# A change to a kernel

A Trainium2 kernel in raw Bass. Each change is traced through the code before it is run; then its result is given, and at the end why.

## The inputs

From the reference program:

~~~python
D_MODEL = 2048
BATCH = 1
SEQ = 256
DEPTH = 1
MIX_WIDTH = D_MODEL
DIFF_WIDTH = MIX_WIDTH // 2
MLA_WIDTH = MIX_WIDTH - DIFF_WIDTH
DIFF_HEAD_DIM = 64
DIFF_V_DIM = 2 * DIFF_HEAD_DIM
DIFF_HEADS = DIFF_WIDTH // DIFF_V_DIM
DIFF_ROT_DIM = DIFF_HEAD_DIM // 4
ROPE_THETA = 500000.0
LAMBDA_INIT_STD = 0.1
MLA_V_DIM = 128
MLA_HEADS = MLA_WIDTH // MLA_V_DIM
MLA_NOPE_DIM = 128
MLA_ROPE_DIM = 64
MLA_ROPE_THETA = 10000.0
Q_LORA_RANK = D_MODEL // 4
KV_LORA_RANK = D_MODEL // 8
D_FF = 4 * D_MODEL
Q_BLOCK = 128
NORM_EPS = 1e-6
N_MOD = 6
DIFF_Q_COLS = DIFF_HEADS * 2 * DIFF_HEAD_DIM
DIFF_K_COLS = DIFF_HEADS * 2 * DIFF_HEAD_DIM
DIFF_V_COLS = DIFF_HEADS * DIFF_V_DIM
IN_COLS = DIFF_Q_COLS + DIFF_K_COLS + DIFF_V_COLS + Q_LORA_RANK + KV_LORA_RANK + MLA_ROPE_DIM
HEAD_DIM = 128
MOBA_HEADS = 8
MOBA_BLOCK = 256
MOBA_TOPK = 3
DSA_HEADS = 8
IDX_HEADS = 16
IDX_DIM = 64
DSA_TOPK_MAX = 256
D_FF_2 = 4 * D_MODEL
ROPE_THETA_2 = 10000.0
Q_CHUNK = 32
RMS_EPS = 1e-6
def setup_inputs(seed=0):
    out = dict(first_inputs(seed))
    for name, value in second_inputs(seed + 1).items():
        if name != "x":
            out[name + "_2"] = value
    return out
def setup_inputs(seed=0):
    import zlib
    import numpy as np
    out = dict(_drawn_inputs(seed))
    spreads = {}
    factors = {'g_norm_mix': 5.476,
     'lambda_q1': 3.966,
     'lambda_k1': 5.527,
     'lambda_q2': 8.0,
     'lambda_k2': 8.0,
     'g_diff_sub': 4.765,
     'g_q_a': 8.0,
     'g_kv_a': 6.742,
     'g_norm_ffn': 2.827,
     'g_pre_mix_2': 2.905,
     'g_post_mix_2': 16.339,
     'g_pre_ffn_2': 49.662,
     'g_post_ffn_2': 89.151}
    for name, (base, spread) in spreads.items():
        noise = np.random.default_rng([zlib.crc32(name.encode()), seed]).standard_normal(out[name].shape)
        drawn = base * np.exp(spread * noise) if base else spread * noise
        out[name] = __import__('jax').numpy.asarray(drawn.astype(out[name].dtype))
    for name, factor in factors.items():
        out[name] = (out[name] * factor).astype(out[name].dtype)
    return out
~~~

## The kernel

This version passes the check below. Parts that the changes do not touch are left out, as marked.

~~~python
from contextlib import ExitStack
import numpy as np
import concourse.bass as bass
from concourse import mybir
ALU = mybir.AluOpType
ACT = mybir.ActivationFunctionType
AX = mybir.AxisListType
F32 = mybir.dt.float32
F32R = mybir.dt.float32r
I32 = mybir.dt.int32
P = 128
D = 2048
S = 256
QT = S // P
KT = D // P
EPS = 1e-6
HEADS = 8
# ... lines 18 to 30 left out
CK = 2
NC = 512
CHUNK = CK * NC
FULL, HALF = KT // CK, KT // CK // 2
RAW, SPLIT = 4, 4
# ... lines 36 to 41 stand in the diff
              ("qb", 4, 4 * (Q_RANK // P // CK)), ("kvb", 4, 4), ("out1", 8, 4 * FULL), ("ff1", 8 * QUARTERS, 8 * FULL * QUARTERS),
# ... lines 43 to 45 left out
    first, chunk, group = {}, 0, 0
    for name, groups, chunks in phases:
        first[name] = (chunk, group)
        chunk, group = chunk + chunks, group + groups
# ... lines 50 to 52 left out
    def turn(dim, half, width=P):
        m = np.zeros((P, P), np.float32)
        for j in range(P):
            r = j % dim
            if r < half:
                m[j + half, j] = -1.0
            elif r < 2 * half:
                m[j - half, j] = 1.0
        return m
# ... lines 62 to 73 left out
    rows = lambda m: np.concatenate([m[t * P:(t + 1) * P] for t in range(QT)], 1)
# ... lines 75 to 80 left out
    at, n = {}, 0
    for name, m in parts:
        at[name] = (n, n + m.shape[1])
# ... lines 84 to 89 left out
VEC, _n = {}, 0
for _rows in VEC_ROWS:
    for _name, _k in _rows:
        VEC[_name] = _n
        _n += _k
VECS = _n
# ... lines 96 to 98 left out
def build(nc, A, out, at):
    first = plan()
# ... lines 101 to 104 left out
    w_ada = [flat("w_ada"), flat("w_ada_2")]
# ... lines 106 to 109 left out
    with ctx:
        def sb(name, shape, dt=F32):
            return ctx.enter_context(nc.sbuf_tensor(name, shape, dt))
        def sem(name):
            return ctx.enter_context(nc.semaphore(name))
        xT = sb("xT", [P, KT, S])
        acts = sb("acts", [P, KT, 2 * S], F32R)
        sb("weights_shift", [P, 16])
        raw = [sb(f"raw{i}", [P, CHUNK]) for i in range(RAW)]
        hi = [sb(f"hi{i}", [P, CHUNK], F32R) for i in range(SPLIT)]
        lo = [sb(f"lo{i}", [P, CHUNK], F32R) for i in range(SPLIT)]
        ada_ring = [sb(f"ada_ring{i}", [P, D // ADA]) for i in range(ADA)]
        cross = sb("cross", [P, 4, S])
        consts = sb("consts_sb", [P, at["inv_d"][1]])
        vecs = sb("vecs", [P, VECS])
        mods = sb("mods", [P, 2 * N_MOD * KT])
        silu = sb("silu", [P, 3 * KT])
        cols = sb("cols", [P, 8, KT])
# ... lines 128 to 130 left out
        tables = sb("tables", [P, 4, S])
        wi = sb("wi", [P, QT, IDX_HEADS])
        top8 = sb("top8", [P, QT, 8])
        work = sb("work", [P, 7, 4 * S])
        with nc.sbuf_tensor("proj", [P, 56, S], F32) as proj:
# ... lines 136 to 138 left out
        ps = ctx.enter_context(nc.psum_tensor("ps", [P, 8, 512], F32))
        def const(name):
            a, b = at[name]
            return consts[:, a:b]
        ident, ones = const("ident"), const("ones")
# ... lines 144 to 146 left out
        ada_acc = lambda a: work[:, 2 * a:2 * a + 2, :].rearrange("p a n -> p (a n)")
        rstd = work[:, 6, 0:S]
        rstd2 = work[:, 6, S:2 * S]
# ... lines 150 to 157 stand in the diff
        stat_rows = work[:, 6, S:2 * S]
        head_root, head_mean, head_tmp = (work[:, 6, k * HEADS * QT:(k + 1) * HEADS * QT] for k in range(3))
# ... lines 160 to 163 left out
        pos_f = cross[0:1, 1, :]
# ... lines 165 to 170 stand in the diff
        start_ring = [proj[:, 16 + 8 * k:24 + 8 * k, :].rearrange("p t n -> p (t n)") for k in range(START)]
        DQ, DK, DV, QL, KL, KPE, VM, QN, QR, KN = 0, 8, 16, 24, 28, 52, 24, 32, 40, 44
        MQ, MK, MV, SQ, SK, SV, QI = 0, 8, 16, 24, 32, 40, 48
        GATE = (48, 52, 8, 12, 16, 20, 32, 36)
        vtok = lambda tile: proj[:, tile:tile + 8, :].rearrange("p (t a) n -> p t (a n)", t=QT)
# ... lines 176 to 181 left out
        hi_ready, lo_ready, weights_used = sem("hi_ready"), sem("lo_ready"), sem("weights_used")
# ... lines 183 to 185 left out
        ada_used, acc_cleared, seg_reduced, mod_ready = (sem(n) for n in ("ada_used", "acc_cleared", "seg_reduced", "mod_ready"))
        wide_ready, rows_summed, rows_copied = sem("wide_ready"), sem("rows_summed"), sem("rows_copied")
        SUMMED = {seg: k + 1 for k, seg in enumerate((4, 5, 6, 7, 8, 9, 10, 11))}
# ... lines 189 to 192 left out
        SUM_ROWS = {seg: v if seg in (9, 10, 11) else v.rearrange("p a n -> p (a n)") for seg, v in SUM_ROWS.items()}
# ... lines 194 to 200 stand in the diff
            sem(n) for n in ("pos_ready", "pos_spread", "pos_copied", "pool_step", "angle_ready", "sin_ready"))
        x_turned, x_ready = sem("x_turned"), sem("x_ready")
        dve_link = sem("dve_link")
# ... lines 204 to 209 stand in the diff
        x_updated = sem("x_updated")
        shift_step, shift_roped = sem("shift_step"), sem("shift_roped")
        turned, rope_step, roped, scored, masked, row_max, neg_max, exp_done, inv_sum, second_scaled, probs_ready = (
            sem(n) for n in ("turned", "rope_step", "roped", "scored", "masked", "row_max", "neg_max", "exp_done",
                             "inv_sum", "second_scaled", "probs_ready"))
        p_turned, pT_ready, pv_done, o_stored = (sem(n) for n in ("p_turned", "pT_ready", "pv_done", "o_stored"))
        dn_sq, dn_sum, dn_diagonal, dn_spread, dn_normed, dn_hi = (
            sem(n) for n in ("dn_sq", "dn_sum", "dn_diagonal", "dn_spread", "dn_normed", "dn_hi"))
        o_hi, o_split = sem("o_hi"), sem("o_split")
        wi_turned, wi_copied, ix_scored, ix_relu, ix_summed = (
# ... lines 220 to 225 stand in the diff
        KINDS = {"diff": (0, 4), "mla": (4, 2), "moba": (6, 2), "dsa": (8, 2)}
# ... lines 227 to 254 left out
        for name, tiles in NORMS:
            adds0[name] = count
# ... lines 257 to 262 stand in the diff
        for name, tiles in NORMS:
# ... lines 264 to 272 left out
        def _(sp):
# ... lines 274 to 283 left out
            for k, name in enumerate(("lambda_q1", "lambda_k1", "lambda_q2", "lambda_k2")):
# ... lines 285 to 315 stand in the diff
                    sp.wait_ge(ada_used, ADA * (4 * KT - 1))
                elif m < 4:
                    sp.wait_ge(scored, 8)
                elif m < 6:
                    sp.wait_ge(pv_done, 4)
# ... lines 321 to 324 left out
            def slot(n, width=NC):
                return raw[n % RAW][:, 0:CK * width].rearrange("p (t n) -> p t n", n=width)
            def groups(n0, d, w, col, per, t0=0):
                for u in range(2):
                    for c in range(per):
                        n = n0 + u * per + c
                        chunk(n, d, (slot(n), w[:, bass.ds(t0 + CK * c, CK), bass.ds(col + u * NC, NC)]))
            def loop(phase, w, col, pairs, per=FULL):
                n0 = first[phase][0]
# ... lines 334 to 341 stand in the diff
                chunk(n, 0, (slot(n), w[:, CK * c:CK * c + CK, 6 * NC:7 * NC]))
            for c in range(FULL):
                n = first["kvlat"][0] + c
                rows = w[:, CK * c:CK * c + CK, 7 * NC:7 * NC + 320]
# ... lines 346 to 392 left out
        def _(pool):
# ... lines 394 to 405 left out
            def link(ins):
                step[0] += 1
                ins.then_inc(pool_step, 1)
                pool.wait_ge(pool_step, step[0])
# ... lines 410 to 433 left out
# ... lines 434 to 440 stand in the diff
                    nc.gpsimd.memset(y[:, :, :], 0.0).then_inc(y_cleared, 1)
# ... lines 442 to 448 stand in the diff
        def _(act):
            def split_chunk(n, d=0):
                if n >= END:
                    return
                act.wait_ge(raw_landed[n % RAW], landed(n) + d * (16 // RAW))
                if n >= SPLIT:
                    act.wait_ge(weights_used, n - SPLIT + 1 + d)
                nc.scalar.activation(hi[n % SPLIT][:, :], raw[n % RAW][:, :], ACT.Copy).then_inc(hi_ready, 1)
            def group(n, g, per=FULL, d=0, dg=0, kind="plain", up=0, dup=0, tile=None, batches={}, after={}):
# ... lines 458 to 513 left out
            def norm_split(name, tile0=0, shift=None, tmp=norm_tmp):
                for q, (a, b) in enumerate(pieces_of(name)):
                    act.wait_ge(normed, split0[name] + q + 1)
                    if shift is None:
                        nc.scalar.activation(acts[:, tile0 + a:tile0 + b, 0:S], tmp[:, a:b, :], ACT.Copy).then_inc(n_hi, 1)
                    else:
                        for t in range(a, b):
                            last = nc.scalar.activation(acts[:, tile0 + t, 0:S], norm_tmp[:, t, :], ACT.Identity,
                                                        bias=mods[:, shift * KT + t:shift * KT + t + 1])
                        last.then_inc(n_hi, 1)
# ... lines 524 to 528 left out
            for t in range(QT):
                for q in range(4):
                    act.wait_ge(x_turned, 4 * t + q + 1)
                    nc.scalar.activation(xT[:, 4 * q:4 * q + 4, t * P:(t + 1) * P],
                                         ps[:, 4 * t + q, :].rearrange("p (j n) -> p j n", n=P), ACT.Copy).then_inc(x_ready, 1)
# ... lines 534 to 555 stand in the diff
# ... lines 556 to 567 left out
            def diff_step(i, extra={}):
                def at_1():
                    if i > 0:
                        diff_store(i - 1)
                    diff_exp(i, 0)
                hooks = {1: at_1, 4: lambda: diff_exp(i, 1), 5: lambda: diff_pT_copy(i, 0), 7: lambda: diff_pT_copy(i, 1)}
                hooks.update(extra)
                return hooks
            def copy_sums(*segs):
                for seg in segs:
                    act.wait_ge(rows_summed, SUMMED[seg])
                    nc.scalar.activation(SUM_ROWS[seg], ps[:, SUM_BANK[seg], :], ACT.Copy).then_inc(rows_copied, 1)
            def query_latent():
# ... lines 581 to 588 stand in the diff
# ... lines 589 to 661 left out
# ... lines 662 to 668 stand in the diff
# ... lines 669 to 686 left out
            feed_forward("ff1", 0, "final", xT)
# ... lines 688 to 694 stand in the diff
# ... lines 695 to 726 left out
            for q in range(4):
                act.wait_ge(x_updated, 4 + q + 1)
# ... lines 729 to 735 stand in the diff
# ... lines 736 to 741 left out
        def _(dve):
            links = [0]
            V = nc.vector
            def link(ins):
                links[0] += 1
                ins.then_inc(dve_link, 1)
                dve.wait_ge(dve_link, links[0])
            def split_chunk(n, d=0):
                if n >= END:
                    return
                dve.wait_ge(hi_ready, n + 1 + d)
                V.tensor_tensor(lo[n % SPLIT][:, :], raw[n % RAW][:, :], hi[n % SPLIT][:, :].bitcast(F32), ALU.subtract)\
                    .then_inc(lo_ready, 1)
            def ada(u, n, place, d=0, dcol=None):
# ... lines 756 to 759 left out
                dve.wait_ge(ada_used, ADA * (n - 1) + u + 1 + d * ADA)
# ... lines 761 to 779 stand in the diff
                    split_chunk(n + c + SPLIT, d)
# ... lines 781 to 790 left out
            def plain(dst):
                def run(left):
                    V.tensor_copy(dst, left).then_inc(group_out, 1)
                return run
            def values(dst):
                def run(left):
                    V.tensor_copy(dst, left.rearrange("p (t j) n -> p t (j n)", t=QT)).then_inc(group_out, 1)
                return run
# ... lines 799 to 889 left out
            def scale_cols(k, g, seg):
                link(V.scalar_tensor_tensor(cols[:, k, :], mods[:, seg * KT:(seg + 1) * KT], 1.0, vecs[:, VEC[g]:VEC[g] + KT],
                                            ALU.add, ALU.mult))
                return lambda t: cols[:, k, t:t + 1]
# ... lines 894 to 896 left out
            def rope(x, cos, sin, bank=4):
                k, n = ropes[0], x.shape[1]
                ropes[0] += 1
                rot = ps[:, bank:bank + (n + 1) // 2, :].rearrange("p b (j n) -> p (b j) n", n=S)[:, 0:n, :]
                dve.wait_ge(turned, k + 1)
                V.tensor_tensor(cross[:, 0:n, :], rot, spread(sin, n), ALU.mult).then_inc(rope_step, 1)
                V.tensor_tensor(x, x, spread(cos, n), ALU.mult).then_inc(rope_step, 1)
                dve.wait_ge(rope_step, 2 * k + 2)
                V.tensor_tensor(x, x, cross[:, 0:n, :], ALU.add).then_inc(roped, 1)
                dve.wait_ge(roped, k + 1)
# ... lines 907 to 941 left out
# ... lines 942 to 957 stand in the diff
# ... lines 958 to 974 left out
            def diff_step(i, extra={}):
                def at_3():
                    if 3 in extra:
                        extra[3]()
                    diff_max(i, 1)
                hooks = {c: f for c, f in extra.items() if c != 3}
                hooks.update({0: lambda: diff_max(i, 0), 2: lambda: diff_probs(i, 0), 3: at_3, 5: lambda: diff_probs(i, 1)})
                return hooks
            def rope_keys(h):
                return lambda: rope(proj[:, DK + 4 + 2 * h:DK + 6 + 2 * h, :], cos_d, sin_d, 7)
# ... lines 985 to 992 stand in the diff
            group(*first["kvlat"], tiles=3, out=kv_latent, after=diff_step(3, {
# ... lines 994 to 1115 left out
                mla_max(1, 0)
# ... lines 1117 to 1123 stand in the diff
            for p, (g, q, c) in enumerate(OUT1):
# ... lines 1125 to 1129 left out
                if p == out1_last[g]:
                    dve.wait_ge(weights_used, n0 + p + 1)
                    residual(range(4 * q, 4 * q + 4), 2)(out_banks(g0 + g))
# ... lines 1133 to 1139 stand in the diff
                with dve.Fori(0, 2) as i:
# ... lines 1141 to 1161 left out
            def middle_segments():
# ... lines 1163 to 1169 stand in the diff
                V.memset(pair_wide[:, :, 0:16], 1.0)
# ... lines 1171 to 1292 left out
            squared_groups("o2", "post", 0, lambda q: [(10 * KT + 8 + (0, 3, 5)[q] + k, 4, 0) for k in range((3, 2, 2)[q])] if q < 3 else (),
                           lambda q: plain(y[:, 4 * q:4 * q + 4, :]), output_after)
# ... lines 1295 to 1301 stand in the diff
            spread_root(tok(0))
            dve.wait_ge(rs_spread, spreads[0])
            norm_split("preffn", xT, scale, lambda t: mod(9, t), ps[:, 5, S:2 * S])
            dve.wait_ge(acts_ready, split_done["preffn"])
# ... lines 1306 to 1311 left out
# ... lines 1312 to 1318 stand in the diff
# ... lines 1319 to 1326 left out
        def _(pe):
# ... lines 1328 to 1331 left out
            def product(h, l, right, out, start, stop):
                M(out, h, right[:, 0:S], start=start, stop=False)
                M(out, h, right[:, S:2 * S], start=False, stop=False)
                return M(out, l, right[:, 0:S], start=False, stop=stop)
            def group(n, g, per=FULL, d=0, dg=0, src=acts, tile0=0, width=NC, places=(0, 1, 2, 3), fresh=None, middle=None, batches={},
# ... lines 1337 to 1339 left out
                for c in range(per):
# ... lines 1341 to 1352 left out
                    last.then_inc(weights_used, 1)
                    if middle is not None and c == MIDDLE:
                        middle()
                    if c in batches:
# ... lines 1357 to 1364 stand in the diff
                for t in range(QT):
# ... lines 1366 to 1370 left out
            def value_group(n, g, middle=None, batches={}, pairs=False, after={}):
                free(g)
                for c in range(FULL):
# ... lines 1374 to 1380 left out
                    last.then_inc(weights_used, 1)
                    if middle is not None and c == MIDDLE:
                        middle()
                    if c in batches:
# ... lines 1385 to 1392 stand in the diff
                    for u in range(2):
                        group(n0 + u * per, g0 + u, per, i * (2 * per), i * 2, tile0=tile0, fresh=fresh if u == 0 else None)
            turns = [0]
            def turn(matrix, x, g, bank=4):
                k, n = turns[0], x.shape[1]
                turns[0] += 1
                if k > 0:
                    pe.wait_ge(roped, k)
                pe.wait_ge(group_out, g + 1)
                for b in range(0, n, 2):
# ... lines 1403 to 1423 stand in the diff
                    last.then_inc(seg_reduced, 1)
            def spread_sum(name, bank=4):
                tiles = norm_tiles[name]
                if tiles > 4:
                    pe.wait_ge(sq_added, adds0[name] + tiles // 4 - 1)
                else:
                    pe.wait_ge(sq_ready, piece0[name] + 1)
                tiles = min(tiles, 4)
                for j in range(tiles):
                    last = M(ps[:, bank, 0:S], ones, sq_sum[:, j, :], start=j == 0, stop=j == tiles - 1)
                last.then_inc(sum_spread, 1)
# ... lines 1435 to 1449 left out
            for t in range(QT):
                for q in range(4):
                    for j in range(4):
                        last = nc.tensor.transpose(ps[:, 4 * t + q, j * P:(j + 1) * P], xtok()[:, t, (4 * q + j) * P:(4 * q + j + 1) * P], ident)
# ... lines 1454 to 1490 stand in the diff
# ... lines 1491 to 1531 left out
# ... lines 1532 to 1552 stand in the diff
                    pe.wait_ge(dn_sq, h + 1)
                    for c in range(HEADS * QT // 2):
                        at = h * HEADS * QT // 2 + c
                        last = M(ps[:, 4, at:at + 1], work[:, h, c * P:(c + 1) * P], ones[:, 0:1], start=True, stop=True)
                last.then_inc(dn_sum, 1)
            def rows_3():
# ... lines 1559 to 1565 stand in the diff
# ... lines 1566 to 1571 left out
                group(n0 + 2 * u, g0 + u, 2, tile0=8, width=384, places=(0, 1, 2), fresh={0: (acts_ready, split0["qlat"] + 1)} if u == 0 else None,
                      after={c: hooks[2 * u + c] for c in range(2) if 2 * u + c in hooks})
# ... lines 1574 to 1669 left out
            def step_scores(i, t):
                if i == 0:
# ... lines 1672 to 1682 stand in the diff
# ... lines 1683 to 1823 left out
    table, at = constants()
# ... lines 1825 to 1833 left out
~~~

## The check

Each version is built for the chip and then run in the instruction-level simulator with its race detector on. The run must end, and the outputs must be finite and agree with the reference within bounds. A version can fail by a data race, a semaphore race, a deadlock, NaN or inf, wrong values, a read of memory that it has not written, or a refusal by the build. The simulator fills memory that was never written with NaN and refuses most reads of bytes that still belong to an earlier tile.

## Change 1, to the kernel above

~~~diff
--- before.py
+++ after.py
@@ -36,6 +36,9 @@
 MIDDLE = 4
 START = 4
 ADA = 2
+OPEN = 3
+BLOCKS = 4
+PAIRS = 3
 N_MOD = 6
 def plan():
     phases = [("qk1", 4, 4 * FULL), ("v1", 2, 2 * FULL), ("qlat", 1, FULL), ("kvlat", 1, FULL),
@@ -150,8 +153,10 @@
         root_tmp = work[:, 6, 2 * S:3 * S]
         silu_wide = work[:, 2, 0:32 * KT].rearrange("p (k n) -> p k n", n=32)
         mod_rows = work[:, 2, NC:2 * NC]
+        block_rows = [work[:, 3, 0:NC], mod_rows]
         diff_pT = work[:, 5, :].rearrange("p (k j n) -> p k j n", k=QT, j=2)
-        pair_tiles = [[ada_ring[0][:, :], ada_ring[1][:, :]], [work[:, 0, :], work[:, 1, :]]]
+        pair_tiles = [[ada_ring[0][:, :], ada_ring[1][:, :]], [work[:, 0, :], work[:, 1, :]],
+                      [proj[:, 36 + 4 * u:40 + 4 * u, :].rearrange("p t n -> p (t n)") for u in range(2)]]
         tok = lambda k: work[:, 6, QT * k:QT * k + QT]
         diagonal = work[:, 6, 2 * S:3 * S].rearrange("p (t n) -> p t n", t=QT)
         pair_wide = work[:, 2, 0:32 * KT].rearrange("p (k n) -> p k n", n=32)
@@ -165,6 +170,7 @@
         pos = work[:, 4, 0:S]
         ang = [work[:, 4, (1 + k) * S:(2 + k) * S] for k in range(3)]
         norm_tmp, kv_norm_tmp = proj[:, 32:48, :], proj[:, 30:32, :]
+        block_tmp = [proj[:, 48 + 4 * i:52 + 4 * i, :] for i in range(2)]
         sq_sum, sq_piece = proj[:, 48:52, :], [proj[:, 52:56, :], cross]
         stat_piece = [sq_sum, cross[:, :, :], sq_piece[0], sq_sum]
         stat_cols = ps[:, 4, S:S + 2 * QT]
@@ -194,7 +200,7 @@
         scale_tiles = ([ada_ring[u][:, :] for u in range(2)]
                       + [proj[:, 8 + 4 * k:12 + 4 * k, :].rearrange("p t n -> p (t n)") for k in range(4)])
         scale_landed = [sem(f"scale_landed{i}") for i in range(6)]
-        pair_landed = [sem(f"pair_landed{i}") for i in range(2)]
+        pair_landed = [sem(f"pair_landed{i}") for i in range(PAIRS)]
         vecs_turned, vecs_ready, silu_exp = (sem(n) for n in ("vecs_turned", "vecs_ready", "silu_exp"))
         lam_exp_in, lam_exp, lam_row, lam_spread, lam_ready = (sem(n) for n in ("lam_exp_in", "lam_exp", "lam_row", "lam_spread", "lam_ready"))
         pos_ready, pos_spread, pos_copied, pool_step, angle_ready, sin_ready = (
@@ -204,6 +210,7 @@
         sq_ready, sq_added, sum_spread, normed, n_hi, acts_ready = (
             sem(n) for n in ("sq_ready", "sq_added", "sum_spread", "normed", "n_hi", "acts_ready"))
         mean_ready, root_taken = sem("mean_ready"), sem("root_taken")
+        rows_block, turned_block, mods_block = sem("rows_block"), sem("turned_block"), sem("mods_block")
         y_cleared = sem("y_cleared")
         stat_copied = sem("stat_copied")
         stat_ready, stat_read, rs_diagonal, rs_spread = (sem(n) for n in ("stat_ready", "stat_read", "rs_diagonal", "rs_spread"))
@@ -220,6 +227,10 @@
             sem(n) for n in ("wi_turned", "wi_copied", "ix_scored", "ix_relu", "ix_summed"))
         y_turned, y_copied = sem("y_turned"), sem("y_copied")
         PARTS = {first[p][0] + c: k for p, k in (("kvlat", 2), ("qb", 4), ("ki2", 2)) for c in range(FULL)}
+        FIRST = OPEN * FULL
+        PER_BLOCK = FIRST // BLOCKS
+        block_chunks = [(c, g) for c in range(FULL // BLOCKS) for g in range(OPEN)]
+        pair_after = {FIRST + 5 * p // 4: p for p in range(2 * KT)}
         def landed(n):
             return 16 * sum(PARTS.get(m, 1) for m in range(n % RAW, n + 1, RAW))
         PLACE = (0, 2, 1, 3)
@@ -257,6 +268,8 @@
             count += {"mix": 3}.get(name, 0)
         def pieces_of(name):
             tiles = norm_tiles[name]
+            if name == "mix":
+                return [(t, t + 2) for t in range(0, KT, 2)]
             return [(0, 2), (2, 4), (4, 8), (8, 12), (12, 16)] if tiles == KT else [(0, tiles)]
         norm_tiles = dict(NORMS)
         split0, count = {}, 0
@@ -285,31 +298,27 @@
                 load(lam_rows[0:1, k * DIFF_DH:(k + 1) * DIFF_DH], A[name])
             load(pos_i, A["positions"])
             sp.dma_start(xtok(), A["x"][0].rearrange("(t p) d -> p t d", p=P)).then_inc(x_landed, 16)
-            def start_tile(u, n, seg, row):
-                if n is not None:
-                    sp.wait_ge(ada_used, n)
-                sp.dma_start(start_ring[u], w_ada[0][row, seg * D:(seg + 1) * D]).then_inc(start_landed[u], 16)
-            for u in range(START):
-                start_tile(u, None, 0, slice(u * P, (u + 1) * P))
-            for s in range(2):
-                with sp.Fori(0, KT // START - (s == 0)) as i:
-                    for u in range(START):
-                        k = START * (s == 0) + u
-                        start_tile(u, i * (START * ADA) + ADA * (KT * s + k - START + 1), s, bass.ds(i * (START * P) + k * P, P))
+            def start_tile(n):
+                b, s, m = n // 8, 1 - n % 8 // 4, n % 4
+                if n >= START:
+                    sp.wait_ge(ada_used, ADA * (n - START + 1))
+                rows = w_ada[0][4 * P * m:4 * P * (m + 1), s * D + b * NC:s * D + (b + 1) * NC]
+                sp.dma_start(start_ring[n % START].rearrange("p (t n) -> p t n", n=NC), rows.rearrange("(t p) n -> p t n", p=P))\
+                    .then_inc(start_landed[n % START], 16)
             def chunk(n, d, *parts):
+                if n in pair_after:
+                    ada_pair(pair_after[n])
                 if n >= RAW:
                     sp.wait_ge(lo_ready, n - RAW + 1 + d)
                 for dst, src in parts:
                     sp.dma_start(dst, src).then_inc(raw_landed[n % RAW], 16)
-                if n % 2 and 0 <= (n - 3) // 2 < 2 * KT:
-                    ada_pair((n - 3) // 2)
             def ada_pair(p):
-                if p >= 2:
-                    sp.wait_ge(ada_used, ADA * (2 * KT + p - 1))
+                if p >= PAIRS - 1:
+                    sp.wait_ge(ada_used, ADA * (2 * KT + p - PAIRS + 1))
                 seg, k, half = 2 + p // KT, p % KT, D // ADA
                 for u in range(2):
-                    sp.dma_start(pair_tiles[p % 2][u], w_ada[0][k * P:(k + 1) * P, seg * D + u * half:seg * D + (u + 1) * half])\
-                        .then_inc(pair_landed[p % 2], 16)
+                    sp.dma_start(pair_tiles[p % PAIRS][u], w_ada[0][k * P:(k + 1) * P, seg * D + u * half:seg * D + (u + 1) * half])\
+                        .then_inc(pair_landed[p % PAIRS], 16)
             def scale_half(m):
                 k, u, half = m // 2, m % 2, D // ADA
                 if m < 2:
@@ -334,8 +343,17 @@
                 with sp.Fori(0, pairs) as i:
                     groups(n0, i * (2 * per), w, i * (2 * NC) + col, per)
             w = tiled["w_in"]
-            for pair in range(2):
-                groups(2 * FULL * pair, 0, w, 2 * pair * NC, FULL)
+            for b in range(BLOCKS):
+                for n in range(8 * b + (2 if b else 0), 8 * b + 8):
+                    start_tile(n)
+                for j, (c, g) in enumerate(block_chunks):
+                    n, k = PER_BLOCK * b + j, 4 * b + CK * c
+                    if j >= RAW and b + 1 < BLOCKS:
+                        start_tile(8 * (b + 1) + j - RAW)
+                    chunk(n, 0, (slot(n), w[:, k:k + CK, g * NC:(g + 1) * NC]))
+            for c in range(FULL):
+                n = FIRST + c
+                chunk(n, 0, (slot(n), w[:, CK * c:CK * c + CK, OPEN * NC:(OPEN + 1) * NC]))
             groups(first["v1"][0], 0, w, 4 * NC, FULL)
             for c in range(FULL):
                 n = first["qlat"][0] + c
@@ -434,7 +452,7 @@
             nc.gpsimd.memset(ang[2], 0.0).then_inc(angle_ready, 1)
             for s in range(5, 2 * N_MOD):
                 if s == 5:
-                    pool.wait_ge(seg_reduced, 5)
+                    pool.wait_ge(seg_reduced, 3)
                     for a in range(3):
                         nc.gpsimd.memset(ada_acc(a), 0.0).then_inc(acc_cleared, 1)
                     pool.wait_ge(ada_used, ADA * KT * 5)
@@ -442,7 +460,7 @@
                 if s == 11:
                     pool.wait_ge(x_updated, 8)
                     nc.gpsimd.memset(y[:, :, :], 0.0).then_inc(y_cleared, 1)
-                    pool.wait_ge(seg_reduced, 11)
+                    pool.wait_ge(seg_reduced, 9)
                     nc.gpsimd.memset(ada_acc(0), 0.0).then_inc(acc_cleared, 1)
                 segment(KT * s, w_ada[s // N_MOD], s % N_MOD)
         @block.scalar
@@ -534,22 +552,37 @@
             act.wait_ge(x_ready, 4 * QT)
             for q in range(4):
                 square("mix", q, xT)
-            act.wait_ge(angle_ready, 1)
-            nc.scalar.activation(tables[:, :, :], tables[:, :, :], ACT.Sin).then_inc(sin_ready, 1)
             norm_root()
             def copy_rows(seg):
                 act.wait_ge(ada_used, ADA * KT * (seg + 1))
-                if seg:
-                    act.wait_ge(seg_reduced, seg)
-                nc.scalar.activation(mod_rows, ps[:, min(5 + seg, 6), :], ACT.Copy).then_inc(rows_copied, 1)
-            copy_rows(0)
-            for n in range(SPLIT):
-                split_chunk(n)
-            copy_rows(1)
-            act.wait_ge(mod_ready, 2)
-            norm_split("mix", shift=0)
-            for g in range(4):
-                group(FULL * g, g)
+                act.wait_ge(turned_block, 2 * BLOCKS) if seg == 2 else act.wait_ge(seg_reduced, seg - 2)
+                nc.scalar.activation(mod_rows, ps[:, 6, :], ACT.Copy).then_inc(rows_copied, 1)
+            def copy_block(i):
+                act.wait_ge(ada_used, ADA * START * (i + 1))
+                if i >= 2:
+                    act.wait_ge(turned_block, i - 1)
+                nc.scalar.activation(block_rows[i % 2], ps[:, 6 + i % 2, :], ACT.Copy).then_inc(rows_block, 1)
+            def block_hi(b, c):
+                act.wait_ge(normed, split0["mix"] + 2 * b + c + 1)
+                for t in range(CK * c, CK * c + CK):
+                    k = 4 * b + t
+                    last = nc.scalar.activation(acts[:, k, 0:S], block_tmp[b % 2][:, t, :], ACT.Identity, bias=mods[:, k:k + 1])
+                last.then_inc(n_hi, 1)
+            for b in range(BLOCKS):
+                copy_block(2 * b)
+                copy_block(2 * b + 1)
+                for j in range(2):
+                    split_chunk(PER_BLOCK * b + j)
+                act.wait_ge(mods_block, 2 * b + 2)
+                for c in range(FULL // BLOCKS):
+                    block_hi(b, c)
+                for j in range(2, PER_BLOCK):
+                    split_chunk(PER_BLOCK * b + j)
+            for j in range(SPLIT):
+                split_chunk(FIRST + j)
+            act.wait_ge(angle_ready, 1)
+            nc.scalar.activation(tables[:, :, :], tables[:, :, :], ACT.Sin).then_inc(sin_ready, 1)
+            group(FIRST, OPEN)
             def diff_exp(i, t):
                 act.wait_ge(neg_max, 2 * i + t + 1)
                 s = ps[:, 4:6, :].rearrange("p b (j n) -> p (b j) n", n=S)
@@ -581,8 +614,8 @@
                 act.wait_ge(group_out, first["kvlat"][1])
                 square("qlat", 0, proj[:, QL:QL + 4, :])
             n0, g0 = first["v1"]
-            group(n0, g0, after=diff_step(0, {0: lambda: copy_rows(2)}))
-            group(n0 + FULL, g0 + 1, after=diff_step(1))
+            group(n0, g0, after=diff_step(0))
+            group(n0 + FULL, g0 + 1, after=diff_step(1, {3: lambda: copy_rows(2)}))
             group(*first["qlat"], after=diff_step(2))
             group(*first["kvlat"], after=diff_step(3, {0: query_latent, 3: norm_root, 6: lambda: norm_split("qlat", 8)}))
             def key_latent():
@@ -662,7 +695,7 @@
             output_square(3)
             copy_stats("ffn")
             root(tok(0), tok(1))
-            act.wait_ge(mod_ready, 5)
+            act.wait_ge(mod_ready, 3)
             norm_split("ffn", shift=3)
             def feed_forward(phase, up0, name, src):
                 n0, g0 = first[phase]
@@ -688,7 +721,7 @@
             copy_stats("final")
             root(tok(0), tok(1))
             root(tok(3), tok(1))
-            act.wait_ge(mod_ready, 8)
+            act.wait_ge(mod_ready, 6)
             norm_split("premix", shift=6)
             n0, g0 = first["qk2a"]
             for g in range(4):
@@ -729,7 +762,7 @@
                 piece_square("preffn", q, xT)
             copy_stats("preffn")
             root(tok(0), tok(1))
-            act.wait_ge(mod_ready, 11)
+            act.wait_ge(mod_ready, 9)
             norm_split("preffn", shift=9)
             feed_forward("ff2", 4 * QUARTERS, "postffn", y)
             copy_stats("postffn")
@@ -761,19 +794,15 @@
                 V.scalar_tensor_tensor(part, ada_ring[u][:, :].unsqueeze(1), col, part, ALU.mult, ALU.add).then_inc(ada_used, 1)
             def clear(k, acc, reduced=0):
                 if reduced:
-                    dve.wait_ge(seg_reduced, reduced)
+                    dve.wait_ge(seg_reduced, reduced - 2)
                 V.memset(ada_acc(acc), 0.0).then_inc(acc_cleared, 1)
                 dve.wait_ge(acc_cleared, k - 4)
             def finish_row(seg):
-                dve.wait_ge(seg_reduced, seg + 1)
+                dve.wait_ge(seg_reduced, seg - 1)
                 b = VEC["b_ada"] + seg * KT
                 V.tensor_tensor(mods[:, seg * KT:(seg + 1) * KT].rearrange("p (j c) -> p j c", c=4),
                                 ps[:, TURN_BANK.get(seg, 7), :].rearrange("p (c j n) -> p n j c", c=4, j=4)[:, 0],
                                 vecs[:, b:b + KT].rearrange("p (j c) -> p j c", c=4), ALU.add).then_inc(mod_ready, 1)
-            def finish(seg):
-                dve.wait_ge(seg_reduced, seg + 1)
-                b = VEC["b_ada"] + seg * KT
-                V.tensor_tensor(mods[:, seg * KT:(seg + 1) * KT], ps[:, 5 + seg % 3, 0:KT], vecs[:, b:b + KT], ALU.add).then_inc(mod_ready, 1)
             def group(n, g, per=FULL, d=0, dg=0, tiles=4, adas=(), out=None, middle=None, batches={}, after={}):
                 halves = ADA * len(adas)
                 for c in range(per):
@@ -942,16 +971,48 @@
             for q in range(4):
                 add_squares("mix", q)
             root("mix")
-            finish_row(0)
-            for n in range(SPLIT):
-                split_chunk(n)
-            finish_row(1)
-            dve.wait_ge(mod_ready, 2)
-            norm_split("mix", xT, scale_cols(0, "g_norm_mix", 1), lambda t: mod(0, t), rstd)
+            def finish_block(i):
+                b, s = i // 2, 1 - i % 2
+                at = s * KT + 4 * b
+                dve.wait_ge(turned_block, i + 1)
+                ins = V.tensor_tensor(mods[:, at:at + 4], ps[:, 6 + i % 2, 0:4], vecs[:, VEC["b_ada"] + at:VEC["b_ada"] + at + 4], ALU.add)
+                ins.then_inc(mods_block, 1)
+                dve.wait_ge(mods_block, i + 1)
+            def block_normed(b, c):
+                for t in range(CK * c, CK * c + CK):
+                    k = 4 * b + t
+                    last = V.scalar_tensor_tensor(block_tmp[b % 2][:, t, :], xT[:, k, :], cols[:, 0, k:k + 1], rstd, ALU.mult, ALU.mult)
+                last.then_inc(normed, 1)
+            def block_low(b, c):
+                dve.wait_ge(n_hi, split0["mix"] + 2 * b + c + 1)
+                for t in range(CK * c, CK * c + CK):
+                    k = 4 * b + t
+                    last = V.scalar_tensor_tensor(acts[:, k, S:2 * S], block_tmp[b % 2][:, t, :], mod(0, k),
+                                                  acts[:, k, 0:S].bitcast(F32), ALU.add, ALU.subtract)
+                last.then_inc(acts_ready, 1)
+            for b in range(BLOCKS):
+                n0 = PER_BLOCK * b
+                finish_block(2 * b)
+                at = slice(4 * b, 4 * b + 4)
+                link(V.scalar_tensor_tensor(cols[:, 0, at], mods[:, KT + 4 * b:KT + 4 * b + 4], 1.0,
+                                            vecs[:, VEC["g_norm_mix"] + 4 * b:VEC["g_norm_mix"] + 4 * b + 4], ALU.add, ALU.mult))
+                for c in range(FULL // BLOCKS):
+                    block_normed(b, c)
+                finish_block(2 * b + 1)
+                split_chunk(n0)
+                block_low(b, 0)
+                split_chunk(n0 + 1)
+                block_low(b, 1)
+                for j in range(2, PER_BLOCK):
+                    split_chunk(n0 + j)
+            split_chunk(FIRST)
+            for g in range(OPEN):
+                split_chunk(FIRST + g + 1)
+                dve.wait_ge(weights_used, FIRST - OPEN + g + 1)
+                plain(proj[:, DQ + 4 * g:DQ + 4 * g + 4, :])(ps[:, 2 * g:2 * g + 2, :].rearrange("p b (j n) -> p (b j) n", n=S))
             dve.wait_ge(sin_ready, 1)
-            for g in range(4):
-                group(FULL * g, g, out=plain(proj[:, DQ + 4 * g:DQ + 4 * g + 4, :]),
-                      middle=g and (lambda: rope(proj[:, DQ + 4 * g - 4:DQ + 4 * g, :], cos_d, sin_d)) or None)
+            group(FIRST, OPEN, out=plain(proj[:, DQ + 4 * OPEN:DQ + 4 * OPEN + 4, :]),
+                  after={2 * g + 2: lambda g=g: rope(proj[:, DQ + 4 * g:DQ + 4 * g + 4, :], cos_d, sin_d) for g in range(OPEN)})
             def diff_max(i, t):
                 dve.wait_ge(scored, 2 * i + t + 1)
                 s = ps[:, 4:6, :].rearrange("p b (j n) -> p (b j) n", n=S)
@@ -985,8 +1046,8 @@
             dve.wait_ge(lam_ready, 1)
             n0, g0 = first["v1"]
             group(n0, g0, out=values(vtok(DV)[:, :, 0:NC]), after=diff_step(0, {1: rope_keys(0), 3: rope_keys(1)}))
-            group(n0 + FULL, g0 + 1, out=values(vtok(DV)[:, :, NC:2 * NC]), after=diff_step(1, {3: lambda: finish_row(2)}))
-            group(*first["qlat"], out=plain(proj[:, QL:QL + 4, :]), after=diff_step(2))
+            group(n0 + FULL, g0 + 1, out=values(vtok(DV)[:, :, NC:2 * NC]), after=diff_step(1))
+            group(*first["qlat"], out=plain(proj[:, QL:QL + 4, :]), after=diff_step(2, {3: lambda: finish_row(2)}))
             def kv_latent(left):
                 V.tensor_copy(proj[:, KL:KL + 2, :], left[:, 0:2, :])
                 V.tensor_copy(proj[:, KPE, :], left[:, 2, :]).then_inc(group_out, 1)
@@ -1117,7 +1178,7 @@
             hooks = {2: lambda: mla_probs(0, 0), 3: lambda: mla_probs(0, 1), 7: first_low, 9: lambda: mla_probs(1, 0),
                      10: lambda: mla_max(1, 1), 11: lambda: mla_probs(1, 1), 14: lambda: mla_low(1)}
             def third_sum():
-                dve.wait_ge(mod_ready, 5)
+                dve.wait_ge(mod_ready, 3)
                 ffn_scale.append(scale_cols(1, "g_norm_ffn", 4))
             ffn_scale = []
             hooks.update({29: lambda: finish_row(4), 30: third_sum})
@@ -1133,7 +1194,7 @@
             dve.wait_ge(stat_ready, stat_at["ffn"] + 1)
             inverse_root(stat_cols[:, 0:QT], 1.0 / D, tok(0), tok(1), tok(2))
             spread_root(tok(0))
-            dve.wait_ge(mod_ready, 5)
+            dve.wait_ge(mod_ready, 3)
             dve.wait_ge(rs_spread, 1)
             norm_split("ffn", xT, ffn_scale[0], lambda t: mod(3, t), ps[:, 5, 0:S])
             def up_groups(n, g, k, dn=0, dg=0, dk=0, adas=lambda i, u: ()):
@@ -1163,7 +1224,7 @@
                 for seg in (5, 6, 7):
                     finish_row(seg)
                 clear(8, 0, 6)
-                dve.wait_ge(mod_ready, 8)
+                dve.wait_ge(mod_ready, 6)
                 premix.append(scale_cols(2, "g_pre_mix_2", 7))
                 link(V.tensor_tensor(cols[:, 2, :], cols[:, 2, :], vecs[:, VEC["g_final"]:VEC["g_final"] + KT], ALU.mult))
                 g_final = vecs[:, VEC["g_final"]:VEC["g_final"] + KT].unsqueeze(2).to_broadcast([P, KT, 16])
@@ -1295,7 +1356,7 @@
             scale_piece("post", g0 + 3, 3, 3)
             post("post", 5)
             finish_row(10)
-            dve.wait_ge(mod_ready, 11)
+            dve.wait_ge(mod_ready, 9)
             scale = scale_cols(4, "g_pre_ffn_2", 10)
             dve.wait_ge(stat_ready, stat_at["preffn"] + 1)
             inverse_root(stat_cols[:, 0:QT], 1.0 / D, tok(0), tok(1), tok(2))
@@ -1312,7 +1373,7 @@
             up_groups(n0 + 8 * FULL * e, g0 + 8 * e, 4 * QUARTERS + 4 * e, adas=lambda i, u: [(11 * KT + 12 + u, 0, i * 2, i * 2)])
             def last_segment():
                 finish_row(11)
-                dve.wait_ge(mod_ready, 12)
+                dve.wait_ge(mod_ready, 10)
                 post_cols("g_post_ffn_2", 11, 5)
             def down_after(q):
                 hooks = {4: lambda: scale_piece("postffn", g0 + 8 * e + 4 + q - 1, q - 1, 5)} if q else {}
@@ -1357,8 +1418,8 @@
                         index_batch(batches[c])
                     if c in after:
                         after[c]()
-                    if pairs and c % 2:
-                        pair((n + c) // 2)
+                    if pairs and n + c in pair_after:
+                        pair(pair_after[n + c])
             def normed_pieces(name):
                 return {a: (acts_ready, split0[name] + q + 1) for q, (a, b) in enumerate(pieces_of(name))}
             def value_product(out, k, hw, lw, start, stop):
@@ -1385,8 +1446,8 @@
                         index_batch(batches[c])
                     if c in after:
                         after[c]()
-                    if pairs and c % 2:
-                        pair((n + c) // 2)
+                    if pairs and n + c in pair_after:
+                        pair(pair_after[n + c])
             def loop(phase, pairs, per=FULL, tile0=0, fresh=None):
                 n0, g0 = first[phase]
                 with pe.Fori(0, pairs) as i:
@@ -1403,21 +1464,14 @@
                     m = min(2, n - b)
                     last = M(ps[:, bank + b // 2, 0:m * S], const(matrix), x[:, b:b + m, :], start=True, stop=True)
                 last.then_inc(turned, 1)
-            def reduce_segment(seg, acc):
-                pe.wait_ge(ada_used, ADA * KT * (seg + 1))
-                if seg >= 3:
-                    pe.wait_ge(mod_ready, seg - 2)
-                for t in range(KT):
-                    last = M(ps[:, 5 + seg % 3, t:t + 1], ada_acc(acc)[:, t * P:(t + 1) * P], ones[:, 0:1], start=True, stop=True)
-                last.then_inc(seg_reduced, 1)
             def sum_rows(seg, acc):
                 pe.wait_ge(ada_used, ADA * KT * (seg + 1))
                 for j in range(4):
                     last = M(ps[32 * j:32 * j + 32, SUM_BANK[seg], :], ones[:, 0:32], ada_acc(acc)[:, j * NC:(j + 1) * NC], start=True, stop=True)
                 last.then_inc(rows_summed, 1)
             def turn_sums(*segs):
-                pe.wait_ge(rows_copied, 4 + SUMMED[segs[-1]])
-                pe.wait_ge(mod_ready, segs[0])
+                pe.wait_ge(rows_copied, 2 + SUMMED[segs[-1]])
+                pe.wait_ge(mod_ready, segs[0] - 2)
                 for seg in segs:
                     for c in range(4):
                         last = nc.tensor.transpose(ps[:, TURN_BANK[seg], c * P:(c + 1) * P], SUM_ROWS[seg][:, c * P:(c + 1) * P], ident)
@@ -1454,37 +1508,70 @@
                     last.then_inc(x_turned, 1)
             pe.wait_ge(x_ready, 4 * QT)
             pe.wait_ge(wide_ready, 1)
-            for s in range(2):
-                for k in range(KT):
-                    n = KT * s + k
-                    pe.wait_ge(start_landed[n % START], 16 * (n // START + 1))
+            def start_tile(n):
+                i, m = n // START, n % START
+                pe.wait_ge(start_landed[m], 16 * (i + 1))
+                if m == 0 and i >= 2:
+                    pe.wait_ge(mods_block, i - 1)
+                for j in range(4):
+                    last = M(ps[32 * j:32 * j + 32, 6 + i % 2, :], silu_wide[:, 4 * m + j, :], start_ring[m][:, j * NC:(j + 1) * NC],
+                             start=m == 0, stop=m == START - 1)
+                last.then_inc(ada_used, ADA)
+            def turn_block(i):
+                pe.wait_ge(rows_block, i + 1)
+                for c in range(4):
+                    last = M(ps[:, 6 + i % 2, c:c + 1], block_rows[i % 2][:, c * P:(c + 1) * P], const("pick")[:, 0:1],
+                             start=c == 0, stop=c == 3)
+                last.then_inc(turned_block, 1)
+            def start_chunk(n):
+                b, (c, g) = n // PER_BLOCK, block_chunks[n % PER_BLOCK]
+                if g == 0:
+                    pe.wait_ge(acts_ready, split0["mix"] + 2 * b + c + 1)
+                pe.wait_ge(lo_ready, n + 1)
+                h = hi[n % SPLIT][:, :].rearrange("p (t n) -> p t n", n=NC)
+                l = lo[n % SPLIT][:, :].rearrange("p (t n) -> p t n", n=NC)
+                for t in range(CK):
+                    k = 4 * b + CK * c + t
                     for j in range(4):
-                        last = M(ps[32 * j:32 * j + 32, 5 + s, :], silu_wide[:, k, :], start_ring[n % START][:, j * NC:(j + 1) * NC],
-                                 start=k == 0, stop=k == KT - 1)
-                    last.then_inc(ada_used, ADA)
-                if s == 0:
-                    spread_sum("mix")
+                        js = slice(j * P, (j + 1) * P)
+                        last = product(h[:, t, js], l[:, t, js], acts[:, k, :], ps[:, 2 * g + j // 2, (j % 2) * S:(j % 2 + 1) * S],
+                                       k == 0 and j % 2 == 0, k == KT - 1 and j % 2 == 1)
+                last.then_inc(weights_used, 1)
+            for m in range(START):
+                start_tile(m)
+            spread_sum("mix")
+            turn_block(0)
+            for m in range(START):
+                start_tile(START + m)
+            turn_block(1)
+            for b in range(BLOCKS):
+                for j in range(PER_BLOCK):
+                    start_chunk(PER_BLOCK * b + j)
+                    if j >= 2 and b + 1 < BLOCKS:
+                        start_tile(8 * (b + 1) + j - 2)
+                if b + 1 < BLOCKS:
+                    start_tile(8 * (b + 1) + 4)
+                    turn_block(2 * b + 2)
+                    for m in range(5, 8):
+                        start_tile(8 * (b + 1) + m)
+                    turn_block(2 * b + 3)
             def turn_rows(seg):
-                pe.wait_ge(rows_copied, seg + 1)
-                if seg:
-                    pe.wait_ge(mod_ready, seg)
+                pe.wait_ge(rows_copied, seg - 1)
+                pe.wait_ge(mods_block, 2 * BLOCKS) if seg == 2 else pe.wait_ge(mod_ready, seg - 2)
                 for c in range(4):
                     last = nc.tensor.transpose(ps[:, 7, c * P:(c + 1) * P], mod_rows[:, c * P:(c + 1) * P], ident)
                 last.then_inc(seg_reduced, 1)
             def pair(p):
                 seg, k = 2 + p // KT, p % KT
-                pe.wait_ge(pair_landed[p % 2], 32 * (p // 2 + 1))
+                pe.wait_ge(pair_landed[p % PAIRS], 32 * (p // PAIRS + 1))
                 if k == 0:
-                    pe.wait_ge(rows_copied, seg)
+                    pe.wait_ge(mods_block, 2 * BLOCKS) if seg == 2 else pe.wait_ge(rows_copied, seg - 2)
                 for j in range(4):
                     last = M(ps[32 * j:32 * j + 32, 6, :], silu_wide[:, k, :],
-                             pair_tiles[p % 2][j // 2][:, (j % 2) * NC:(j % 2 + 1) * NC], start=k == 0, stop=k == KT - 1)
+                             pair_tiles[p % PAIRS][j // 2][:, (j % 2) * NC:(j % 2 + 1) * NC], start=k == 0, stop=k == KT - 1)
                 last.then_inc(ada_used, ADA)
-            turn_rows(0)
-            turn_rows(1)
-            for g in range(4):
-                group(FULL * g, g, pairs=True, fresh=normed_pieces("mix") if g == 0 else None,
-                      middle=g and (lambda: turn("turn_diff", proj[:, DQ + 4 * g - 4:DQ + 4 * g, :], g - 1)) or None)
+            group(FIRST, OPEN, pairs=True,
+                  after={2 * g + 1: lambda g=g: turn("turn_diff", proj[:, DQ + 4 * g:DQ + 4 * g + 4, :], OPEN - 1) for g in range(OPEN)})
             def diff_scores(i, t):
                 if t == 0:
                     pe.wait_ge(roped, 3 if i < 2 else 5)
@@ -1532,21 +1619,21 @@
             def turn_keys(h):
                 return lambda: turn("turn_diff", proj[:, DK + 4 + 2 * h:DK + 6 + 2 * h, :], first["v1"][1] - 1, 7)
             def rows_2():
-                pe.wait_ge(o_stored, 1)
+                pe.wait_ge(o_stored, 2)
                 turn_rows(2)
             def query_sum():
                 pe.wait_ge(o_stored, 3)
                 spread_sum("qlat", 7)
             n0, g0 = first["v1"]
             value_group(n0, g0, pairs=True, after=diff_step(0, {1: turn_keys(0), 3: turn_keys(1)}, (roped, 5)))
-            value_group(n0 + FULL, g0 + 1, pairs=True, after=diff_step(1, {2: rows_2}, (mod_ready, 3)))
-            group(*first["qlat"], pairs=True, after=diff_step(2))
+            value_group(n0 + FULL, g0 + 1, pairs=True, after=diff_step(1))
+            group(*first["qlat"], pairs=True, after=diff_step(2, {2: rows_2}, (mod_ready, 1)))
             group(*first["kvlat"], width=384, places=(0, 1, 2), pairs=True, after=diff_step(3, {2: query_sum}, (mean_ready, 2)))
             def key_sum():
                 pe.wait_ge(probs_ready, 8)
                 spread_sum("kvlat", 5)
             def key_turn():
-                pe.wait_ge(rows_copied, 4)
+                pe.wait_ge(rows_copied, 2)
                 turn("turn64", proj[:, KPE:KPE + 1, :], first["qb"][1] - 1, 6)
             def head_sums():
                 for h in range(2):
@@ -1559,7 +1646,7 @@
                 pe.wait_ge(o_stored, 4)
                 turn_rows(3)
             def head_spread():
-                pe.wait_ge(mod_ready, 4)
+                pe.wait_ge(mod_ready, 2)
                 pe.wait_ge(roped, 6)
                 for h in range(2):
                     pe.wait_ge(dn_diagonal, h + 1)
@@ -1672,11 +1759,11 @@
                     pe.wait_ge(shift_roped, 8 + 2 + 1)
                     pe.wait_ge(ix_relu, BATCHES)
                     if t:
-                        pe.wait_ge(rows_copied, 4 + SUMMED[9])
+                        pe.wait_ge(rows_copied, 2 + SUMMED[9])
                 elif t:
                     pe.wait_ge(o_stored, 4 + i)
                 elif i == 1:
-                    pe.wait_ge(mod_ready, 10)
+                    pe.wait_ge(mod_ready, 8)
                 b = step_banks(i, t)
                 for j in range(4):
                     last = M(b[:, j % 2, (j // 2) * S:(j // 2 + 1) * S], proj[:, QUERY[i] + j, t * P:(t + 1) * P], proj[:, KEYS[i] + j, :],
~~~

### Trace

1. Hunks in order.
- Constants OPEN=3, BLOCKS=4, PAIRS=3.
- `block_rows` (work row 3, `mod_rows`); third pair tile in proj 36:44; `block_tmp` in proj 48:56.
- `pair_landed` grows to 3; new sems `rows_block`, `turned_block`, `mods_block`.
- `FIRST`, `PER_BLOCK`, `block_chunks`, `pair_after`; eight pieces for "mix".
- SP: start tiles of four row blocks by 512 columns; pairs issued before their chunk; w_in order for the first three groups.
- Pool, ACT, DVE, PE: `seg_reduced`, `mod_ready`, `rows_copied` waits drop by two; the opening is interleaved in four blocks; Sin moves later; segment 2's rows are copied and turned one step later.

2. Start tile arithmetic. n=0: b=0, s=1, m=0, rows 0:512, columns 2048:2560. n=4: s=0. n=31: b=3, s=0, m=3, rows 1536:2048, columns 1536:2048. Total 32 tiles, each `then_inc(ada_used, ADA)`: 64, the old total of 2·16·2. Each ring slot is 8·256=2048 floats, viewed as 4×512, so `start_ring[m][:, j*NC:...]` is row block 4m+j, matching `silu_wide[:, 4 * m + j, :]`. Quadrant j holds only the sum for its own j, so the four must be added.

3. Are they added? `turn_block` multiplies `block_rows` by `const("pick")[:, 0:1]`. This needs ones at one partition per quadrant. The constant's definition is in left-out lines, so its value cannot be confirmed. Given that, column c, partition p gets element 512b+128c+p, which is `mods[:, s*KT+4b+c]`, agreeing with `at = s * KT + 4 * b`.

4. Written bits. In `start_tile`, m==0 starts each quadrant j on its own; the Trainium skill's PSUM page gives the clear as bank × written quadrants, so the four do not disturb each other. In `turn_block`, c=0 clears the whole bank and c=1..3 overwrite on clear bits. In `start_chunk`, k==0 with even j starts the bank; odd j finds clear bits and overwrites, and k=1..15 accumulates. Sound.

5. Banks 6 and 7. i=0 goes to bank 6. ACT reads after `ada_used` 8; PE turns after `rows_block` 1; DVE reads after `turned_block` 1 and raises `mods_block` to 1. Tile 8 (i=2) waits `mods_block >= 1`; tile 28 (i=7) waits 6, meaning i=5 finished. `block_rows[i % 2]` is rewritten after `turned_block >= i-1`, meaning turn i-2. Pair 0 takes bank 6 after `mods_block` 8. All closed.

6. Banks 0 to 5. Group 2 uses banks 4 and 5, where `spread_sum("mix")` put bank 4. Chunk 2 follows the `acts_ready` wait of chunk 0, and DVE's `root("mix")` precedes that. DVE copies g after `weights_used >= 22+g`; the last chunks of the groups are 21, 22 and 23, so each copy reads finished banks while PE is elsewhere. `turn` waits `group_out >= 3` before writing banks 4 and 5. The fourth group's own banks and `free` are not printed; g=3 is the index it had before, and if pairs alternate by parity with a wait for group g-2, bank 2/3 is covered by `group_out` 2.

7. Does the opening deadlock? PE first: tiles 0-3, sum, turn 0 (needs ACT copy 0), tiles 4-7, turn 1. SP's tile 7 waits `ada_used` 8, available. Block 0: chunks 0-5 need lo 1-6; ACT's hi for chunk 4 waits `weights_used` 1, and chunk 0 is runnable. SP issues tile 8 (wait 10), chunk 4 (lo 1), tile 9 (12), chunk 5, then tiles 10-15, the last waiting 24, reached by PE's tile 11 after chunk 5. ACT copy 2 waits 24 too, then PE's tile 12 (`mods_block` 2), turn 2, tiles 13-15, ACT copy 3 at 32. DVE finishes 2, writes `normed`, finishes 3; ACT has split chunks 6 and 7 and then waits `mods_block` 4. No cycle. Middle: tile 25 waits 44, tile 21, which follows turn 4; that needs ACT copy 4, after splits of chunks up to 11, all issued. Last: tile 31 waits 56, tile 27, before block 2's end. It runs.

8. Same-engine reads after writes. `block_low` reads `block_tmp` written by DVE; its `n_hi` wait goes through ACT's `normed` wait. `cols` is linked. `finish_block` waits its own `mods_block`. Rewriting `block_tmp[b % 2]` at b+2 follows `n_hi` of b. `block_tmp[0]` lies over `sq_sum`, whose PE reader finished before the root. The rope reads of `plain` output come after `turned`, itself after `group_out` 3.

9. Pair ring. p=0 at chunk 24, p=2 at 26, p=4 at 29, p=16 at 44, p=31 at 62; chunks are distinct and below 64. p=2 overwrites start slots 2 and 3 in proj 36:44: wait `2*(32+2-2)=64`, every start tile used. p=3 waits 66, pair 0 used. Semaphore `32*(p//3+1)` has one load in flight. SP at p waits for pair p-3, behind chunk n-4 or n-3, already issued. `norm_tmp` for "qlat" touches only 32:36. Could `scale_half` overwrite `ada_ring` early? It waits `ADA*(4*KT-1)`=126, pairs through 30; 30%3=0, the last in that ring, and 31 is in work. Closed.

10. Segment 2. Pair 15 follows chunk 42. ACT's hook 3 at chunk 43 copies at `ada_used` 96; it splits chunk 47 first, needing chunk 43 used. PE's pair 16 after chunk 44 waits `rows_copied` 1: available. `rows_2` in qlat hook 2 waits `o_stored` 2, supplied by ACT hook 1, which calls `diff_store(i - 1)` with i = 2. DVE's hook 3 gives `mod_ready` 1, the guard now named in that step for bank 7.

11. Renumbered counts. The block segments raise none of the three old semaphores, so each falls by two: `seg_reduced` 5→3, 11→9; `mod_ready` 5→3, 8→6, 11→9, 12→10, 10→8, 4→2; `rows_copied` 4+→2+. `clear` and `finish_row` subtract inside. Printed waits agree; no stale one is seen.

12. Ropes: PE turns at c=1,3,5, DVE ropes at 2,4,6. Turn 1 waits `roped` 1, which DVE reaches once chunk 26 is used. `diff_scores` still wants 3. Sin is before ACT's `group`, and DVE waits `sin_ready` before it.

13. Early use of work row 3 by unprinted code (lambda, positions) is not visible. The new names `at` and `b` in the DVE body shadow nothing printed that this body reads directly; `build`'s own `at` is still what `const` reads.

14. No fault found. The riskiest new access is the SP write of pair 2 over start slots 2 and 3, closed by `sp.wait_ge(ada_used, ADA * (2 * KT + p - PAIRS + 1))`. Residual doubt lies in `pick`, work row 3 and the bank choice of the fourth group. The forecast is a pass.

Verdict before the run: it passes the check (chance of passing: 82 in 100).

### Result

The version deadlocked.

~~~text
DeadlockException: Deadlock detected!
simulate(): machine quiescent with 13 timeline(s) still parked — deadlock:
  Core 0: PE waits for DVE, DVE waits for ACT, ACT waits for SP, SP waits for PE.
  The program has branches, so an instruction said to be still to come may never run.
  Core 0: PE is stuck at I-9385 (EventSemaphore, just before kernel.py:1465): roped (Sem178) is 1 and must be >= 2. DVE I-5061 (TensorTensor, kernel.py:934) would add 1, but comes 3 instructions after I-5056, where DVE is stuck; 5 more instructions would add to it.
  Core 0: DVE is stuck at I-5056 (TensorTensor, kernel.py:786): hi_ready (Sem113) is 32 and must be >= 33. ACT I-2546 (Activation, kernel.py:474) would add 1, but comes 1 instruction af
~~~

## Trying a fix

PE stands in `turn` with k=2, the hook at c=5 of `group(FIRST, OPEN)`, and needs `roped` 2. DVE adds that in its c=4 hook, but first splits chunk 32 and waits `hi_ready` 33. ACT and SP lie in the cut part; by arithmetic, ACT lacks raw chunk 32, and before loading it SP issues pair 7, waiting `ada_used` 2*(32+7-3+1)=74. That is pair 4, which PE runs after chunk 29, behind the same c=5 hook. `if n in pair_after:` ties chunk n to PE's chunk n-3 or n-4. The slip recurs at every p%4==3, and at distance 4 wherever PE awaits the same step's hook. DVE's step c loads chunk c+4, so the distance must be at least 5. Issuing each pair two chunks later gives 5 or 6 everywhere; moving one hook would not.

~~~diff
--- before.py
+++ after.py
@@ -307,6 +307,6 @@
                     .then_inc(start_landed[n % START], 16)
             def chunk(n, d, *parts):
-                if n in pair_after:
-                    ada_pair(pair_after[n])
+                if n - 2 in pair_after:
+                    ada_pair(pair_after[n - 2])
                 if n >= RAW:
                     sp.wait_ge(lo_ready, n - RAW + 1 + d)
~~~

Chunk 32 now follows pair 5, which waits 70, pair 2 after chunk 26, so DVE reaches its rope. PE's pair at chunk n needs chunk n+1 issued, which waits `lo_ready` n-2, already reached. Pair 31 moves to chunk 64; the old code issued it after chunk 65, so that phase likely takes it outside a loop. Ring slots and counts are unchanged. Wrong values through `pick`, or a later hidden wait, remain the risks; a pass is likelier. Chance of passing: 80 in 100.

The patched version passed the check.

The run confirms that the cycle is gone and the check is passed; the patched version was not run on a chip. The patch cures the fault and gives up two chunks of each pair's head start. "the distance must be at least 5" is too strong: 4 would already break the reported cycle; whether a left-out hook needs 5 was not tested. "The slip recurs at every p%4==3" is too broad as well: the lag of 3 recurs, but pair 3 waits for pair 0, which PE runs after chunk 24 with no hook before it in that group, and the failing run got past it. That pair 31's chunk lies outside a loop rested on left-out lines.

## Why change 1 failed

The deciding rule comes from the code: each queue waits in its own order, so a load held for a ring slot holds all loads behind it. In the earlier passing kernel, a pair's load followed its chunk and needed a pair used six chunks back, which kept it clear of the hooks. A chip would hang too: these are real semaphore waits.

The trace in hindsight. Step 9 went wrong: "SP at p waits for pair p-3, behind chunk n-4 or n-3, already issued." The lags are right. But an issued weight chunk does not mean a used pair. The step never asked which hooks PE runs before it uses the pair, nor what stays unissued while SP waits.

Step 12 checked only turn 1. There, chunk 30's pair 5 needs 70, given by pair 2 after chunk 26, so that turn does pass. Turn 2 was not followed.

Step 10 had applied the rule that a split comes before the hook, but only to ACT at chunk 43. Its own conclusion, "PE's pair 16 after chunk 44 waits `rows_copied` 1: available", is false on that premise. SP's `chunk(47)` first calls `ada_pair(19)`, since 24 + 95 // 4 = 47, and that waits `ada_used` for 2·(32 + 19 − 2) = 98, which pair 16 supplies. Pair 16 waits for ACT's copy, which comes after ACT's split of chunk 47.

The order of ACT's split and hook stands in left-out lines; if it is as step 10 gives it, this second cycle lay behind the one reported. The patched version removes it too, because pair 19 then follows chunk 48's load.

Step 7's walk through the opening blocks is consistent with a run that reached `hi_ready` 32.

To carry over. When a load that waits for a ring slot is moved ahead of another load on the same queue, find the instruction that frees the slot and every wait before it on its engine, then check that none of those waits, nor that instruction's own, needs a load now held back, directly or through another engine. Do this for each trip, not only the first.
